# A change to a kernel

A Trainium2 kernel in raw Bass for eight cores. Each change is traced through the code before it is run; then its result is given, and at the end why.

## The inputs

From the reference program:

~~~python
D_MODEL = 1024
BATCH = 1
SEQ = 1024
DEPTH = 1
ATT_HEADS = 16
ATT_KV_HEADS = 4
ATT_HEAD_DIM = 64
ATT_WINDOW = 128
ATT_BLOCK = 128
ROPE_THETA = 10000.0
MLSTM_HEADS = 4
MLSTM_V_DIM = D_MODEL // MLSTM_HEADS
MLSTM_QK_DIM = MLSTM_V_DIM // 2
MLSTM_CHUNK = 128
MLSTM_CONV = 4
D_FF = 2816
RMS_EPS = 1e-5
ATT_Q_W = ATT_HEADS * ATT_HEAD_DIM
ATT_KV_W = ATT_KV_HEADS * ATT_HEAD_DIM
ML_QK_W = MLSTM_HEADS * MLSTM_QK_DIM
ML_V_W = MLSTM_HEADS * MLSTM_V_DIM
SPLITS = (ATT_Q_W, ATT_KV_W, ATT_KV_W, ML_QK_W, ML_QK_W, ML_V_W, ML_V_W,
          MLSTM_HEADS, MLSTM_HEADS, D_MODEL, D_MODEL)
IN_PROJ_W = sum(SPLITS)
kernel_name = "hybrid_swa_sink_mlstm_macaron"
_drawn_inputs = setup_inputs
def setup_inputs(seed: int = 0) -> dict:
    key = jax.random.key(seed)
    ks = jax.random.split(key, 24)
    f32 = jnp.float32
    def nrm(k, shape, scale):
        return jax.random.normal(k, shape, f32) * scale
    def gain(k, shape):
        return 1.0 + 0.02 * jax.random.normal(k, shape, f32)
    L = DEPTH
    return {
        "x": jax.random.normal(ks[0], (BATCH, SEQ, D_MODEL), f32),
        "ffn1_norm": gain(ks[1], (L, D_MODEL)),
        "ffn1_w_gate": nrm(ks[2], (L, D_MODEL, D_FF), D_MODEL ** -0.5),
        "ffn1_w_up": nrm(ks[3], (L, D_MODEL, D_FF), D_MODEL ** -0.5),
        "ffn1_w_down": nrm(ks[4], (L, D_FF, D_MODEL), D_FF ** -0.5),
        "mix_norm": gain(ks[5], (L, D_MODEL)),
        "w_in": nrm(ks[6], (L, D_MODEL, IN_PROJ_W), D_MODEL ** -0.5),
        "b_i": nrm(ks[7], (L, MLSTM_HEADS), 0.1),
        "b_f": jnp.linspace(3.0, 6.0, MLSTM_HEADS, dtype=f32)[None, :] + nrm(ks[8], (L, MLSTM_HEADS), 0.1),
        "attn_sinks": nrm(ks[9], (L, ATT_HEADS), 1.0),
        "conv_w": nrm(ks[10], (L, MLSTM_CONV, 2 * ML_QK_W), MLSTM_CONV ** -0.5),
        "conv_b": nrm(ks[11], (L, 2 * ML_QK_W), 0.01),
        "head_norm": gain(ks[12], (L, ML_V_W)),
        "w_att": nrm(ks[13], (L, ATT_Q_W, D_MODEL), ATT_Q_W ** -0.5),
        "w_mlstm": nrm(ks[14], (L, ML_V_W, D_MODEL), ML_V_W ** -0.5),
        "w_out": nrm(ks[15], (L, D_MODEL, D_MODEL), D_MODEL ** -0.5),
        "ffn2_norm": gain(ks[16], (L, D_MODEL)),
        "ffn2_w_gate": nrm(ks[17], (L, D_MODEL, D_FF), D_MODEL ** -0.5),
        "ffn2_w_up": nrm(ks[18], (L, D_MODEL, D_FF), D_MODEL ** -0.5),
        "ffn2_w_down": nrm(ks[19], (L, D_FF, D_MODEL), D_FF ** -0.5),
        "final_norm": gain(ks[20], (D_MODEL,)),
    }
def setup_inputs(seed=0):
    import zlib
    import numpy as np
    out = dict(_drawn_inputs(seed))
    spreads = {}
    factors = {'ffn1_norm': 5.741,
     'mix_norm': 5.124,
     'b_i': 64.0,
     'attn_sinks': 64.0,
     'conv_b': 64.0,
     'head_norm': 176.139,
     'ffn2_norm': 27.091,
     'final_norm': 25.673}
    for name, (base, spread) in spreads.items():
        noise = np.random.default_rng([zlib.crc32(name.encode()), seed]).standard_normal(out[name].shape)
        drawn = base * np.exp(spread * noise) if base else spread * noise
        out[name] = __import__('jax').numpy.asarray(drawn.astype(out[name].dtype))
    for name, factor in factors.items():
        out[name] = (out[name] * factor).astype(out[name].dtype)
    return out
~~~

## The kernel

This version passes the check below. Parts that the changes do not touch are left out, as marked.

~~~python
from contextlib import ExitStack
import numpy as np
import concourse.bass as bass
from concourse import mybir
from concourse.alu_op_type import AluOpType as ALU
ACT = mybir.ActivationFunctionType
F32 = mybir.dt.float32
F32R = mybir.dt.float32r
CORES = 8
P = 128
D = 1024
S = 1024
KT = D // P
HALF = 512
F = 2816
FT = F // P
PAIRS = FT // 2
# ... lines 18 to 25 left out
OWN = slice(S - P, S)
# ... lines 27 to 34 left out
KH = KT // 2
# ... lines 36 to 44 left out
UNIT_OF = {pj: n for n, pj in enumerate(SEQ)}
BLOCK_OF = {"11": 1, "12": 2, "21": 3, "22": 4, "11 again": 1, "12 again": 2, 1: 1, 2: 2, 4: 4, 5: 5, 6: 1, 7: 3, 3: 2}
WARM = 7
DOWN_ORDER = (4, 5, 7, 6, 1, 3, 2)
# ... lines 49 to 56 left out
ALL_TOKENS, EARLY, LATE = slice(0, S), slice(0, HALF), slice(HALF, S)
# ... lines 58 to 60 left out
U_GATES = FFN_UNITS
U_KM = U_GATES + 1
U_QM = U_KM + 1
U_MIX = U_QM + MH
U_KV = U_MIX + MH - 1 + KT
U_O = U_KV + KT // 2
U_GA = U_O + KT
U_V = U_GA + KT
U_ATT = U_V + KT
U_GM = U_ATT + KT
U_ML = U_GM + KT
# ... lines 72 to 77 stand in the diff
RAW, MID_RAW, KEYS_RAW, LATE_RAW, STATE_RAW, LAST_RAW = 4, 2, 1, 4, 2, 4
KEYS_SLOT = RAW + MID_RAW
LATE_SLOT = KEYS_SLOT + KEYS_RAW
STATE_SLOT = LATE_SLOT + LATE_RAW
LAST_SLOT = STATE_SLOT + STATE_RAW
MERGE_SLOT = LAST_SLOT + LAST_RAW
HEADS_SLOT = MERGE_SLOT + 1
GAIN_SLOT = HEADS_SLOT + 2
DECAY_SLOT = GAIN_SLOT + 1
HEAD_GAIN_SLOT = DECAY_SLOT + 1
RAW_SLOTS = HEAD_GAIN_SLOT + 1
SLOTS, MID_SLOTS, LATE_SLOTS = 3, 2, 4
AHEAD = 5
# ... lines 91 to 113 left out
def slots_of_units(*groups, last=None):
    slots, last = {}, dict(last or {})
    for n in range(FFN_UNITS, N_UNITS):
# ... lines 117 to 164 left out
def hybrid_chunk(nc, up_stream, down_stream, w_stream, x_rows, x_t, cols, ident_d, sinks, rope_d, mask_d, mask_big, chunk_mask,
                 head_gain, final_gain, hidden_d, out):
    with ExitStack() as ctx:
# ... lines 168 to 207 left out
        w_hi = [at_w(f"w_hi{i}", [P, D], F32R) for i in range(SLOTS)]
        w_lo = [at_w(f"w_lo{i}", [P, D], F32R) for i in range(SLOTS)]
# ... lines 210 to 229 left out
        small = {n: keep(n, [P, MH]) for n in ("dn", "rn", "hss", "hroot", "hr", "hs", "scl")}
        one = {n: keep(n, [P, 1]) for n in ("ss2", "ss3", "turn2", "root2", "r2", "s2", "rstd2", "turn")}
# ... lines 232 to 266 left out
        def tiles_at(name, *offsets):
            return [region(at, keep_base)(f"{name}{i}", [P, D]) for i, at in enumerate(offsets)]
# ... lines 269 to 274 left out
        hid_raw = [t for i, at in enumerate((h_base + 6 * tile_bytes, h_base + 7 * tile_bytes, m_base + tile_bytes, m_base))
                   for take in [region(at, keep_base)] for t in [take(f"hid_raw{2 * i + h}", [P, HALF]) for h in range(2)]]
        hid_in = [region(at, keep_base)(f"hid_in{i}", [P, 2, HALF], F32R)
                  for i, at in enumerate((m_base + 2 * tile_bytes, extra_base, extra_base + tile_bytes, c_base))]
# ... lines 279 to 295 left out
        w_hi += [at_h(f"w_hi_mid{i}", [P, D], F32R) for i in range(MID_SLOTS)]
        w_lo += [at_h(f"w_lo_mid{i}", [P, D], F32R) for i in range(MID_SLOTS)]
# ... lines 298 to 349 left out
        x2 = at_ra("x2", [P, D])
        o_t = at_ra("o_t", [P, D])
# ... lines 352 to 354 left out
        f_hi = at_x("f_hi", [P, FT, P], F32R)
        f_lo = at_x("f_lo", [P, FT, P], F32R)
        sil = [at_x(f"sil{i}", [P, HALF]) for i in range(2)]
        hid = [at_x(f"hid{i}", [P, HALF]) for i in range(2)]
        at_h = region(h_base, m_base)
        w_hi += [at_h(f"w_hi_late{i}", [P, D], F32R) for i in range(LATE_SLOTS)]
        w_lo += [at_h(f"w_lo_late{i}", [P, D], F32R) for i in range(LATE_SLOTS)]
        at_m = region(m_base, w_base)
        w_raw += [at_m(f"w_raw_late{i}", [P, D]) for i in range(LATE_RAW)]
        for i, tile in enumerate((lo_tile + 2, lo_tile + 3, hi_tile + 4, hi_tile + 5, lo_tile + 4, lo_tile + 5)):
            w_raw.append(over_window(tile)(f"w_raw_last{i}", [P, D]))
        for i, tile in enumerate((lo_tile + 0, hi_tile + 6, hi_tile + 7, lo_tile + 6, lo_tile + 7, lo_tile + 1)):
            w_raw.append(over_window(tile)(f"w_raw_read{i}", [P, D]))
        ps = [e(nc.psum_tensor(f"ps{i}", [P, S], F32)) for i in range(4)]
# ... lines 369 to 379 left out
        (s_whi, s_wlo, s_unit) = [sem(n) for n in ("s_whi", "s_wlo", "s_unit")]
# ... lines 381 to 383 left out
        b = {n: sem("b_" + n) for n in (
# ... lines 385 to 393 left out
            "y_turned", "y_hi", "y_lo", "x2", "x2_squares", "token_root", "token_rstd", "x2_turned",
            "x2_hi", "x2_lo", "silu2", "hid", "hid_turned", "f_hi", "f_lo", "x3", "x3_squares", "x3_sum",
            "x3_gained", "out_a", "out_b", "stored", "dve_step")}
        split_slots = slots_of_units((SLOTS, -1, 0, N_UNITS), (MID_SLOTS, -1, U_QM, U_KV + 2),
                                     (LATE_SLOTS, -1, U_V + 3, N_UNITS),
                                     last={n % SLOTS: n for n in range(ALL_UNITS - 3, ALL_UNITS)})
        raw_slots = slots_of_units((RAW, -1, 0, N_UNITS), (MID_RAW, -1, U_QM + 2, U_KV + 2),
                                   (KEYS_RAW, -1, U_O + 4, U_OUT),
                                   (LATE_RAW, U_V + 6, U_V + 7, N_UNITS), (STATE_RAW, U_ATT + 2, U_ATT + 3, N_UNITS),
                                   (LAST_RAW, U_GA + 6, U_GA + 7, U_ATT, U_GM + 7, U_GM + 8, N_UNITS),
                                   (1, U_O + 5, U_O + 6, U_GM + 4), (2, U_V + 2, U_V + 3, U_GM),
                                   (1, U_V + 2, U_V + 3, U_D2), (1, U_ATT + 5, U_ATT + 6, N_UNITS),
                                   (1, U_ATT, U_ATT + 1, N_UNITS))
        def slot(n):
            return split_slots[n]
# ... lines 409 to 430 left out
        def done(n):
            if n < UP_UNITS:
                return s_unit, n + 1
            if n < ALL_UNITS:
                i, u = divmod(n - UP_UNITS, DOWN_GROUPS)
                return s_unit, UP_UNITS + PAIRS * i + min(2 * u + 2, PAIRS)
            return s_unit, UP_UNITS + PAIRS * len(DOWN_ORDER) + n - ALL_UNITS + 1
# ... lines 438 to 443 left out
        def load_unit(sp, n):
# ... lines 445 to 460 left out
            elif RAW <= raw(n) < KEYS_SLOT:
                sp.wait_ge(*done(ALL_UNITS - 1))
# ... lines 463 to 467 left out
            elif raw(n) >= STATE_SLOT:
                sp.wait_ge(*done(U_V + KT - 1))
            elif raw(n) >= LATE_SLOT:
                sp.wait_ge(*done(U_V + KT // 2 - 1))
            sp.dma_start(w_raw[raw(n)][:], w_stream[n - FFN_UNITS]).then_inc(s_w[raw(n)], 16)
        def split_hi(act, n):
            act.wait_ge(s_w[raw(n)], 16 * loads[n])
            if split_before[n] is not None:
                act.wait_ge(*done(split_before[n]))
            elif slot(n) < SLOTS:
                act.wait_ge(*done(ALL_UNITS - 1 - (ALL_UNITS - 1 - slot(n)) % SLOTS))
            elif SLOTS <= slot(n) < SLOTS + MID_SLOTS:
                act.wait_ge(*done(ALL_UNITS - 1))
            elif slot(n) >= SLOTS + MID_SLOTS:
                act.wait_ge(b["kh_step"], STEPS)
            nc.scalar.copy(w_hi[slot(n)][:], w_raw[raw(n)][:]).then_inc(s_whi, 1)
# ... lines 484 to 489 left out
        def split_lo(dve, n):
            dve.wait_ge(s_whi, n + 1)
            nc.vector.tensor_tensor(w_lo[slot(n)][:], w_raw[raw(n)][:], w_hi[slot(n)][:].bitcast(F32),
                                    ALU.subtract).then_inc(s_wlo, 1)
# ... lines 494 to 496 left out
        def dve_splits(dve, first, end):
            for n in range(first, end):
                split_lo(dve, n)
        def ready(pe, n):
            pe.wait_ge(s_wlo, n + 1)
        def products(pe, n, targets, ks=D_ORDER, last=True):
# ... lines 503 to 508 left out
            if last:
                mm.then_inc(s_unit, 1)
# ... lines 511 to 513 left out
        def row_products(pe, n, o, hi, lo, k, last):
# ... lines 515 to 519 left out
            mm.then_inc(s_unit, 1)
        def pair_products(pe, n, o, hi, lo, k0, last):
            for kk in range(2):
                k = k0 + kk
                for i, (a, wt) in enumerate(((hi, w_hi), (lo, w_hi), (hi, w_lo))):
                    mm = nc.tensor.matmul(o, a[:, k, :], wt[slot(n)][:, kk * HALF:(kk + 1) * HALF],
                                          start=(k == 0 and i == 0), stop=(k == last and i == 2))
            mm.then_inc(s_unit, 1)
# ... lines 528 to 531 left out
        def pe_square_sums(pe):
            pe.wait_ge(s_acc, len(NORM_STEPS))
            for j in range(KT):
                mm = nc.tensor.matmul(ps[2][:, j:j + 1], sqacc[:, j * P:(j + 1) * P], ones[:], start=True, stop=True,
                                      skip_group_check=True)
# ... lines 537 to 544 left out
        def act_norm(act, j):
# ... lines 546 to 548 left out
            nc.scalar.activation(ra_hi[:, d, t], x[:, d, t], ACT.Copy, scale=col[:, g:g + 1]).then_inc(s_ahi, 1)
            if j == 0:
                nc.scalar.activation(sqacc[:], x[:, d, :], ACT.Square).then_inc(s_acc, 1)
            else:
# ... lines 553 to 555 left out
                nc.scalar.activation(squares_at(j), x[:, d, t], ACT.Square).then_inc(s_sq, 1)
# ... lines 557 to 571 left out
        def dve_square_sum(dve, j):
# ... lines 573 to 575 left out
            nc.vector.tensor_tensor(sqacc[:, t], sqacc[:, t], squares_at(j), ALU.add).then_inc(s_acc, 1)
        def dve_rsqrt(dve, out_t, rec, sv, root_t, ss, inv_n, step, tally):
            nc.vector.reciprocal(rec, root_t).then_inc(step, 1)
            nc.vector.tensor_scalar(sv, ss, inv_n, EPS, ALU.mult, ALU.add).then_inc(step, 1)
# ... lines 580 to 584 left out
            nc.vector.tensor_scalar(sv, sv, -0.5, 1.5, ALU.mult, ALU.add).then_inc(step, 1)
            dve.wait_ge(step, tally.up())
            return nc.vector.tensor_tensor(out_t, rec, sv, ALU.mult)
        def dve_token_rsqrt(dve, norm, tally):
            step = b["dve_step"]
            rec, sv = one["r2"][:], one["s2"][:]
            nc.vector.tensor_scalar(sv, one["ss2"][:], 1.0 / D, EPS, ALU.mult, ALU.add).then_inc(step, 1)
            dve.wait_ge(b["token_root"], norm)
            nc.vector.reciprocal(rec, one["root2"][:]).then_inc(step, 1)
# ... lines 594 to 596 left out
            nc.vector.tensor_scalar(sv, sv, -0.5, 1.5, ALU.mult, ALU.add).then_inc(step, 1)
            dve.wait_ge(step, tally.up())
            nc.vector.tensor_tensor(one["rstd2"][:], rec, sv, ALU.mult).then_inc(b["token_rstd"], 1)
# ... lines 600 to 638 left out
        def window_hi(act, n):
# ... lines 640 to 654 left out
            if n >= SLOTS:
                act.wait_ge(*done(n - SLOTS))
            src, width = left_operand(n)
            nc.scalar.copy(w_hi[n % SLOTS][:, 0:width], src[:, 0:width]).then_inc(s_whi, 1)
        def window_lo(dve, n):
# ... lines 660 to 663 left out
            nc.vector.tensor_tensor(w_lo[n % SLOTS][:, 0:width], src[:, 0:width],
                                    w_hi[n % SLOTS][:, 0:width].bitcast(F32), ALU.subtract).then_inc(s_wlo, 1)
        def dve_s1(dve, p):
# ... lines 667 to 671 left out
            nc.vector.tensor_tensor(raw_tile(p, 5)[:], raw_tile(p, 3)[:], raw_tile(p, 4)[:],
                                    ALU.add).then_inc(f["w_sum"], 1)
# ... lines 674 to 693 left out
        def stored(engine, p, *products):
            for k in [store_of(p, j) for j in products]:
                engine.wait_ge(s_store[k % STORE_SLOTS], 16 * (k // STORE_SLOTS + 1))
        def act_m1_out(act, p):
            act.wait_ge(s_unit, UNIT_OF[p, 1] + 1)
# ... lines 699 to 706 left out
        def act_m6_out(act, p):
            act.wait_ge(s_unit, UNIT_OF[p, 6] + 1)
# ... lines 709 to 715 left out
        def act_m5_out(act, p):
            act.wait_ge(s_unit, UNIT_OF[p, 5] + 1)
# ... lines 718 to 722 left out
        def dve_plain(dve, p, c):
            half = int(c[1]) - 1
            dve.wait_ge(s_unit, len(PLAIN_UNITS) * p + PLAIN_DONE[c])
# ... lines 726 to 749 left out
        def dve_c11(dve, p):
            dve.wait_ge(*taken(p, "m1"))
            dve.wait_ge(s_unit, UNIT_OF[p, 2] + 1)
            nc.vector.tensor_tensor(gu11[p][:], gu11[p][:], two(ps[1]), ALU.add).then_inc(f["c"], 1)
        def dve_c22(dve, p):
            dve.wait_ge(*taken(p, "m5"))
            dve.wait_ge(s_unit, UNIT_OF[p, 7] + 1)
            nc.vector.tensor_tensor(gu22[p][:], gu22[p][:], two(chain(p)), ALU.add).then_inc(f["c"], 1)
        def dve_c12(dve, p):
            dve.wait_ge(*taken(p, "m6"))
            dve.wait_ge(s_unit, UNIT_OF[p, 3] + 1)
            nc.vector.tensor_tensor(gu12[p][:], gu12[p][:], two(ps[2]), ALU.add).then_inc(f["c"], 1)
# ... lines 762 to 770 left out
        def act_gate21(act, p):
            act.wait_ge(s_unit, UNIT_OF[p, 4] + 1)
# ... lines 773 to 845 left out
        def act_squares(act, t):
            act.wait_ge(s_x[t], 32)
            nc.scalar.activation(rows_in[t][:], rows_in[t][:], ACT.Square,
                                 accum_out=ss1[t // KH][:, t % KH:t % KH + 1]).then_inc(s_sq, 1)
# ... lines 850 to 924 left out
        def up_product(pe, n):
# ... lines 926 to 936 left out
            mm.then_inc(s_unit, 1)
        def plain_product(pe, p, at):
# ... lines 939 to 958 left out
            if last:
                mm.then_inc(s_unit, 1)
# ... lines 961 to 1168 left out
        def sp_store(sp, p, j):
            k = store_of(p, j)
            source, value = hidden_of(p, j)
# ... lines 1172 to 1174 left out
            sp.dma_start(hidden_d[j - 1, p], source).then_inc(s_store[k % STORE_SLOTS], 16)
# ... lines 1176 to 1282 left out
        def hidden_hi(act, n):
            for k in hidden_range(n):
                act.wait_ge(s_hid[k % HIDDEN_SLOTS], 16 * (k // HIDDEN_SLOTS + 3))
                if k >= SPLIT_SLOTS:
                    act.wait_ge(s_unit, UP_UNITS + k - SPLIT_SLOTS + 1)
                elif k == 0:
                    act.wait_ge(*done(UNIT_OF[PAIRS - 1, 7]))
# ... lines 1290 to 1298 left out
        def pe_down(pe):
            for n in range(UP_UNITS, ALL_UNITS):
# ... lines 1301 to 1311 left out
                for p in range(2 * u, min(2 * u + 2, PAIRS)):
# ... lines 1313 to 1315 left out
                    for m in range(KH):
                        w = slice(p % 2 * HALF + m * P, p % 2 * HALF + (m + 1) * P)
                        for a, (wt, hl) in enumerate(((w_hi, 0), (w_hi, 1), (w_lo, 0))):
                            mm = nc.tensor.matmul(down_out(i, m), wt[n % SLOTS][:, w], h[:, hl, :],
                                                  start=(p == 0 and a == 0), stop=(p == PAIRS - 1 and a == 2),
                                                  skip_group_check=True)
                    mm.then_inc(s_unit, 1)
        def both_halves(t):
            return t.rearrange("p (h t) -> p h t", h=2)
        def dve_add(dve, target, i, m, wide):
            source = down_out(i, m)
            if wide:
                source, target = source.unsqueeze(1).to_broadcast([P, 2, HALF]), both_halves(target)
            nc.vector.scalar_tensor_tensor(target, source, 0.5, target, ALU.mult, ALU.add).then_inc(s_xadd, 1)
        def dve_adds(dve, i, m):
            j = DOWN_ORDER[i]
            lo, hi = slice(0, HALF), slice(HALF, S)
            if m == 0:
                dve.wait_ge(s_unit, UP_UNITS + PAIRS * (i + 1))
# ... lines 1335 to 1406 left out
        def sp_down_raw(sp, what, u):
            tile = (raw_a, raw_b, raw_c, raw_d)[what][u]
            quarter = (3, 2, 0, 1)[what]
            if what == 0:
                sp.wait_ge(*(done(UNIT_OF[PAIRS - 1, 1]) if u < 4 else (s_wlo, UP_UNITS)))
            else:
                if what == 1:
                    sp.wait_ge(*done(UNIT_OF[PAIRS - 1, 2 if u < 4 else 3]))
                elif what == 2:
                    sp.wait_ge(*done(UP_UNITS - 1))
                else:
                    sp.wait_ge(*done(UNIT_OF[PAIRS - 1, 5]))
# ... lines 1419 to 1421 left out
        def sp_hidden(sp, k):
# ... lines 1423 to 1427 left out
            elif k < 4:
                sp.wait_ge(*done(UNIT_OF[PAIRS - 1, 6]))
            else:
                sp.wait_ge(*done(UNIT_OF[PAIRS - 1, 7]))
            stored = store_of(p, DOWN_ORDER[i])
            sp.wait_ge(s_store[stored % STORE_SLOTS], 16 * (stored // STORE_SLOTS + 1))
# ... lines 1434 to 1495 left out
        def pe_project(pe):
# ... lines 1497 to 1516 left out
            gates(D_ORDER[KH:], EARLY).then_inc(s_unit, 1)
# ... lines 1518 to 1522 left out
            keys(D_ORDER[KH + 2:], early).then_inc(s_unit, 1)
            for c in range(MH):
# ... lines 1525 to 1539 left out
                mm.then_inc(s_unit, 1)
# ... lines 1541 to 1557 left out
            for u in range(KT // 2):
# ... lines 1559 to 1568 left out
                mm.then_inc(s_unit, 1)
# ... lines 1570 to 1588 left out
        def turn_window(pe, s):
# ... lines 1590 to 1598 left out
            for i, o in enumerate(turned(s)):
                for t in range(2):
                    k, block = 2 * p + t, slice(c * P, (c + 1) * P)
                    source = ra[:, i, k, block].bitcast(F32) if p == 0 else window_sum[k][:, block]
                    mm = nc.tensor.transpose(o[:, t * P:(t + 1) * P], source, ident[:])
            mm.then_inc(b["h_cols"], 1)
        def pe_state(pe):
# ... lines 1606 to 1647 left out
            def state(k):
# ... lines 1649 to 1656 left out
                mm.then_inc(s_unit, 1)
# ... lines 1658 to 1745 left out
        def act_attention(act, at):
# ... lines 1747 to 1752 left out
            for i in range(HALF_GROUPS):
                a = i % 2
                if at == scores_at(i) + 1:
                    act.wait_ge(b["neg_max"], i + 1)
                    for bb in range(2):
                        h = 2 * i + bb
                        p = sm[a][:, bb * 2 * P:(bb + 1) * 2 * P]
                        nc.scalar.activation(p, p, ACT.Exp, bias=nm[:, h:h + 1], scale=HD ** -0.5,
                                             accum_out=rs[:, h:h + 1]).then_inc(b["exp"], 1)
# ... lines 1762 to 1773 left out
        def dve_attention(dve, at):
            step = b["dve_step"]
            for i in reversed(range(HALF_GROUPS)):
                a = i % 2
                q = slice(2 * i, 2 * i + 2)
                if at == scores_at(i):
# ... lines 1780 to 1783 left out
                    for bb in range(2):
                        h, c = 2 * i + bb, slice(bb * 2 * P, (bb + 1) * 2 * P)
                        nc.vector.tensor_tensor_reduce(sm[a][:, c], att_bank(i)[:, c], mk[:], 1.0, sink8[:, h:h + 1],
                                                       ALU.add, ALU.max, mx[:, h:h + 1]).then_inc(b["masked"], 1)
# ... lines 1788 to 1790 left out
                    nc.vector.tensor_tensor(sn[:, q], sinkc[:, q], nm[:, q], ALU.add).then_inc(b["sink_less_max"], 1)
                if at == scores_at(i) + 2:
                    dve.wait_ge(b["exp"], 3 * (i + 1))
                    nc.vector.tensor_tensor(rd[:, q], rs[:, q], es[:, q], ALU.add).then_inc(step, 1)
# ... lines 1795 to 1809 left out
        def act_project(act):
            act_splits(act, U_QM, U_QM + MH - 1)
            act_root2(act)
            act.wait_ge(*done(U_GATES))
# ... lines 1814 to 1846 left out
            nc.scalar.activation(yq[:], yq[:], ACT.Copy, scale=float(DK) ** -0.5).then_inc(b["queries"], 1)
# ... lines 1848 to 1863 left out
            act.wait_ge(*done(U_KV - 1))
# ... lines 1865 to 1881 left out
            act.wait_ge(*done(U_O - 1))
# ... lines 1883 to 1895 left out
        def act_state(act):
# ... lines 1897 to 1901 left out
            for s in range(STEPS):
# ... lines 1903 to 1925 left out
                for gate, n in ((sg_o, U_O), (sg_a, U_GA)):
                    if gate_unit(s) == n + KT - 1:
                        act.wait_ge(b["own_lo"], 1)
                        act.wait_ge(*done(n + KT - 1))
# ... lines 1930 to 1946 left out
            act.wait_ge(*done(U_V + KT - 1))
# ... lines 1948 to 1952 left out
        def conv(dve, dst, src, first, c, kind):
            t0 = C_CONV + (2 * c + kind) * 5
            dve.wait_ge(b["first_tap"], convs.n // 3 + 1)
            for t in (2, 1, 0):
                if t < 2:
                    dve.wait_ge(b["conv"], convs.n)
                nc.vector.scalar_tensor_tensor(dst, src(first + t), col[:, t0 + t:t0 + t + 1], dst, ALU.mult,
                                               ALU.add).then_inc(b["conv"], 1)
                convs.up()
        def dve_project(dve):
# ... lines 1963 to 1967 left out
            nc.vector.tensor_tensor(rz[:], ps[0][0:32 + MH, :], r_tt[:], ALU.add).then_inc(b["evacuated"], 1)
# ... lines 1969 to 1973 left out
            nc.vector.tensor_scalar(rz_f, rz_f, col[32:32 + MH, C_BF:C_BF + 1], None,
                                    ALU.add).then_inc(b["gate_biased"], 1)
            dve.wait_ge(s_const2, 16 * N_CONST2)
            nc.vector.scalar_tensor_tensor(chunk(rz_i), chunk(rz_i), col[0:MH, C_BI:C_BI + 1],
                                           cmask[:, 1, :].unsqueeze(2).to_broadcast([MH, NB, P]), ALU.add,
                                           ALU.add).then_inc(step, 1)
# ... lines 1980 to 1984 left out
            def keys_out(c):
                dve.wait_ge(*done(km_unit(c)))
# ... lines 1987 to 1993 left out
            def queries_out(c):
                dve.wait_ge(*done(U_QM + c))
                nc.vector.tensor_copy(zqm[:, c, :], qm_out(c)[:, 1]).then_inc(step, 1)
                dve.wait_ge(step, steps.up())
                nc.vector.tensor_tensor(zqm[:, c, :], qm_out(c)[:, 0], zqm[:, c, :], ALU.add).then_inc(step, 1)
# ... lines 1999 to 2002 left out
            split_lo(dve, km_unit(1))
# ... lines 2004 to 2006 left out
            dve_splits(dve, q_unit(0), q_unit(1) + 1)
            queries_out(2)
            queries_out(3)
            split_lo(dve, km_unit(2))
# ... lines 2011 to 2016 left out
            nc.vector.tensor_tensor_scan(r_b[:], r_d[:], r_f[:], 0.0, ALU.mult, ALU.add).then_inc(step, 1)
# ... lines 2018 to 2024 left out
            nc.vector.tensor_tensor_scan(m_rows[:], r_shift[:], rows[0:MH, :], 0.0, ALU.add,
                                         ALU.max).then_inc(b["rows"], 1)
            keys_out(1)
            dve_splits(dve, q_unit(2), km_unit(3) + 1)
            keys_conv(1)
            dve.wait_ge(b["rows"], 1)
            nc.vector.tensor_tensor(r_mp[:], m_rows[:, S - P - 1:S - P], r_ends[:, PRE - 1:PRE],
                                    ALU.add).then_inc(step, 1)
            nc.vector.tensor_copy(r_e[:, PRE - 1:PRE], r_ends[:, PRE - 1:PRE]).then_inc(step, 1)
            dve.wait_ge(step, steps.up(2))
            for c in reversed(range(PRE - 1)):
                nc.vector.tensor_tensor(r_e[:, c:c + 1], r_e[:, c + 1:c + 2], r_ends[:, c:c + 1],
                                        ALU.add).then_inc(step, 1)
# ... lines 2038 to 2040 left out
            nc.vector.tensor_tensor(chunk(rows[32:32 + MH, :])[:, 0:PRE, :], chunk(rows[0:MH, :])[:, 0:PRE, :],
                                    r_e[:].unsqueeze(2).to_broadcast([MH, PRE, P]), ALU.add).then_inc(step, 1)
# ... lines 2043 to 2046 left out
            nc.vector.tensor_tensor(rows[96:96 + MH, OWN], m_rows[:, OWN], r_b[:, OWN], ALU.add).then_inc(b["rows"], 1)
            nc.vector.tensor_scalar(sink8[:], sinkc[:], HD ** 0.5, None, ALU.mult).then_inc(step, 1)
            steps.up()
            dve_splits(dve, q_unit(4), q_unit(5) + 1)
            keys_out(2)
            dve_splits(dve, q_unit(6), q_unit(7) + 1)
            keys_conv(2)
            keys_out(3)
            dve_splits(dve, U_KV, U_KV + 2)
# ... lines 2056 to 2059 left out
            dve_splits(dve, U_KV + 2, U_KV + 4)
            for c in range(4):
                dve_weigh(dve, c)
                if c == 1:
                    split_lo(dve, U_O)
# ... lines 2065 to 2084 left out
        def pool_rows(pool):
            chunk = lambda t: t.rearrange("h (c l) -> h c l", l=P)
            pool.wait_ge(*done(ALL_UNITS - 1))
# ... lines 2088 to 2094 left out
        def pool_keys(pool):
            for c in range(PRE):
                pool.wait_ge(b["keys_weighed"], c + 1)
                pool.wait_ge(b["key_sum"], c + 1)
                nc.gpsimd.tensor_tensor(ksum[:], ksum[:], kwf[c % 2][:], ALU.add).then_inc(b["key_sum"], 1)
        def dve_rope_q(dve, half):
# ... lines 2101 to 2116 left out
            nc.vector.tensor_tensor(zh, zh, th, ALU.add).then_inc(b["q_rope"], 1)
        def dve_rope_k(dve, t):
# ... lines 2119 to 2134 left out
            nc.vector.tensor_tensor(kdup[:, t], zk3.unsqueeze(2).to_broadcast([P, KV_HEADS, 2, HD]),
                                    kt.rearrange("p j a d -> p j (a d)").unsqueeze(2)
                                    .to_broadcast([P, KV_HEADS, 2, HD]), ALU.add).then_inc(b["k_rope"], 1)
# ... lines 2138 to 2147 left out
        def dve_add_parts(dve, k):
            dve.wait_ge(b["own_hi"], 1)
            dve.wait_ge(*done(U_O - 1))
            t = slice(0, S - P)
            nc.vector.tensor_tensor(window_sum[k][:, t], ra_hi[:, k, t].bitcast(F32),
                                    ra_lo[:, k, t].bitcast(F32), ALU.add).then_inc(s_added, 1)
        def dve_state(dve):
# ... lines 2155 to 2159 left out
            for s in range(STEPS):
# ... lines 2161 to 2170 left out
                if gate_split(LO_STEPS, s) is not None and s % 3 == 0:
                    split_lo(dve, gate_split(LO_STEPS, s))
# ... lines 2173 to 2179 left out
                if gate_split(LO_STEPS, s) is not None and s % 3 != 0:
                    split_lo(dve, gate_split(LO_STEPS, s))
                if s % PRE == PRE - 1:
                    take_sums(s // PRE)
                if s in V_SPLITS:
                    split_lo(dve, U_V + V_SPLITS.index(s))
            for k in range(KT):
                dve_attention(dve, STEPS + k)
                dve_splits(dve, *value_splits(k))
                if k == 1:
                    dve.wait_ge(b["spread"], 1)
                    nc.vector.tensor_tensor(dmt[:].rearrange("p (h l) -> p h l", h=MH),
                                            ps[1][:, HALF:].rearrange("p (h l) -> p h l", h=MH),
                                            mbig[:].unsqueeze(1).to_broadcast([P, MH, P]),
                                            ALU.add).then_inc(b["decay_masked"], 1)
# ... lines 2195 to 2205 left out
        def pe_own(pe):
# ... lines 2207 to 2232 left out
            def pairs(unit, o, hi, lo, half, us):
                for u in range(*us):
                    n = unit(half, u)
                    ready(pe, n)
                    pair_products(pe, n, o[:, half * HALF:(half + 1) * HALF], hi, lo, 2 * u, KT - 1)
# ... lines 2238 to 2242 left out
            def turn_x2(half):
                pe.wait_ge(b["x2"], half + 1)
                pe.wait_ge(*((b["x2_lo"], 4) if half else (b["y_lo"], 2)))
                for t in range(4 * half, 4 * half + 4):
                    mm = nc.tensor.transpose(x2_turned(t), x2[:, t * P:(t + 1) * P], ident[:])
# ... lines 2248 to 2263 left out
            def turn_hidden(blk):
                pe.wait_ge(b["hid"], blk + 1)
                if blk >= 2:
                    pe.wait_ge(b["f_lo"], blk - 1)
# ... lines 2268 to 2290 left out
            for u in range(KT // 2):
                n = f2_unit(F2_BLOCKS, u)
                ready(pe, n)
                for kk in range(2):
                    k = 2 * u + kk
                    for i, (a, wt) in enumerate(((x2_hi, w_hi), (x2_lo, w_hi), (x2_hi, w_lo))):
                        for t in range(2):
                            w0 = (2 * kk + t) * F2_REST
                            mm = nc.tensor.matmul(o[:, t * HALF:t * HALF + F2_REST], a[:, k, :],
                                                  wt[slot(n)][:, w0:w0 + F2_REST],
                                                  start=(k == 0 and i == 0), stop=(k == KT - 1 and i == 2))
                mm.then_inc(s_unit, 1)
            turn_hidden(F2_BLOCKS - 1)
            for half in range(2):
                for u in range(FT // 2):
                    if half == 0 and u == 2:
                        turn_hidden(F2_BLOCKS)
                    if half == 0 and u % 2 == 0:
# ... lines 2309 to 2315 stand in the diff
            nc.scalar.copy(nd[:].rearrange("p h v -> p (h v)"), ps[1][:]).then_inc(b["nd"], 1)
            act_splits(act, U_GM + 1, U_GM + 2)
            act.wait_ge(b["rn"], 1)
            act.wait_ge(b["nd"], 1)
            for h in range(MH):
                nc.scalar.activation(hm[:, h, :], nd[:, h, :], ACT.Square, scale=small["rn"][:, h:h + 1],
                                     accum_out=small["hss"][:, h:h + 1]).then_inc(b["squares"], 1)
            split_hi(act, U_GM + 2)
            act.wait_ge(b["squares"], MH)
            nc.scalar.activation(small["hroot"][:], small["hss"][:], ACT.Sqrt, bias=col[:, C_EPS:C_EPS + 1],
                                 scale=1.0 / DV).then_inc(b["h_root"], 1)
# ... lines 2327 to 2330 left out
            act.wait_ge(*done(U_GM + KT - 1))
# ... lines 2332 to 2336 left out
            def take_x2(half):
                act.wait_ge(b["x2_turned"], half + 1)
                for t in range(4 * half, 4 * half + 4):
                    g = C_GAIN + 2 * KT + t
                    nc.scalar.activation(x2_hi[:, t, :], x2_turned(t), ACT.Copy,
# ... lines 2342 to 2350 left out
            act.wait_ge(b["x2"], 2)
            nc.scalar.activation(ym[:], x2[:], ACT.Square, accum_out=one["ss2"][:]).then_inc(b["x2_squares"], 1)
            act_splits(act, U_F2 + 7, U_F2 + 9)
            act.wait_ge(b["x2_squares"], 1)
            nc.scalar.activation(one["root2"][:], one["ss2"][:], ACT.Sqrt, bias=col[:, C_EPS:C_EPS + 1],
                                 scale=1.0 / D).then_inc(b["token_root"], 1)
            nxt = U_F2 + 9
            for blk in range(F2_BLOCKS + 1):
                width = HALF if blk < F2_BLOCKS else F2_REST
                last = f2_last(blk)
                act_splits(act, nxt, last + AHEAD)
                nxt = last + AHEAD
                if blk >= 2:
                    act.wait_ge(b["hid"], blk - 1)
                act.wait_ge(*done(last))
                act.wait_ge(b["token_rstd"], 1)
                nc.scalar.activation(sil[blk % 2][:, 0:width], ps[2 + blk % 2][:, 0:width], ACT.Silu,
                                     scale=one["rstd2"][:]).then_inc(b["silu2"], 1)
                if blk >= 1:
                    act_hidden(act, blk - 1)
            act_splits(act, nxt, U_D2 + AHEAD)
# ... lines 2372 to 2389 stand in the diff
            return o, slice(4 * blk, 4 * blk + tiles)
        def act_hidden(act, blk):
            o, f = hidden_tiles(blk)
            act.wait_ge(b["hid_turned"], blk + 1)
            nc.scalar.copy(f_hi[:, f, :].rearrange("p t q -> p (t q)"), o).then_inc(b["f_hi"], 1)
        def dve_hidden_lo(dve, blk):
            o, f = hidden_tiles(blk)
            dve.wait_ge(b["f_hi"], blk + 1)
            nc.vector.tensor_tensor(f_lo[:, f, :].rearrange("p t q -> p (t q)"), o,
                                    f_hi[:, f, :].rearrange("p t q -> p (t q)").bitcast(F32),
                                    ALU.subtract).then_inc(b["f_lo"], 1)
        def dve_own(dve):
            step = b["dve_step"]
            dve_splits(dve, U_ATT + 6, U_GM + 1)
            dve.wait_ge(b["den"], 1)
            den = ps[0][:, 0:MH]
            nc.vector.tensor_tensor(small["dn"][:], den, cb[:, PRE, 3, :], ALU.max).then_inc(step, 1)
            dve.wait_ge(step, steps.up())
            nc.vector.scalar_tensor_tensor(small["dn"][:], den, -1.0, small["dn"][:], ALU.mult,
                                           ALU.max).then_inc(step, 1)
            dve.wait_ge(step, steps.up())
            nc.vector.reciprocal(small["rn"][:], small["dn"][:]).then_inc(b["rn"], 1)
            dve_splits(dve, U_GM + 1, U_GM + 3)
            dve.wait_ge(b["h_root"], 1)
            dve_rsqrt(dve, small["scl"][:], small["hr"][:], small["hs"][:], small["hroot"][:], small["hss"][:],
                      1.0 / DV, step, steps).then_inc(step, 1)
            dve.wait_ge(step, steps.up())
            nc.vector.tensor_tensor(small["scl"][:], small["scl"][:], small["rn"][:],
                                    ALU.mult).then_inc(b["h_scale"], 1)
            dve_splits(dve, U_GM + 3, U_GM + 6)
            dve.wait_ge(*done(U_ATT + KT - 1))
# ... lines 2421 to 2423 left out
            dve_splits(dve, U_GM + 6, U_ML + 1)
# ... lines 2425 to 2428 left out
            def merge(half):
                c = slice(half * HALF, (half + 1) * HALF)
                dve.wait_ge(*done(ml_unit(half, 3)))
# ... lines 2432 to 2435 left out
                nc.vector.tensor_tensor(y[:, c], y[:, c], ym[:, c], ALU.add).then_inc(b["y"], 1)
            def merge_lo(half):
                dve.wait_ge(b["y_hi"], half + 1)
                t = slice(4 * half, 4 * half + 4)
# ... lines 2440 to 2443 left out
            def residual(half):
                c = slice(half * HALF, (half + 1) * HALF)
                dve.wait_ge(*done(out_unit(half, 3)))
                nc.vector.tensor_tensor(x2[:, c], ps[0][:, c], x1t[:, c], ALU.add).then_inc(b["x2"], 1)
# ... lines 2448 to 2454 left out
            dve_splits(dve, U_ML + 1, U_OUT - 1)
            merge(0)
            dve_splits(dve, U_OUT - 1, U_OUT + 1)
            merge_lo(0)
            dve_splits(dve, U_OUT + 1, U_OUT + 3)
            merge(1)
            dve_splits(dve, U_OUT + 3, U_OUT + 5)
            merge_lo(1)
            dve_splits(dve, U_OUT + 5, U_F2)
            residual(0)
            split_lo(dve, U_F2)
            x2_low(0)
            residual(1)
            dve_splits(dve, U_F2 + 1, U_F2 + 5)
            x2_low(1)
            dve_splits(dve, U_F2 + 5, U_F2 + 9)
# ... lines 2471 to 2474 left out
            for blk in range(F2_BLOCKS + 1):
                width = HALF if blk < F2_BLOCKS else F2_REST
                last = f2_last(blk)
                dve_splits(dve, nxt, last + AHEAD)
                nxt = last + AHEAD
                if blk >= 2:
                    dve.wait_ge(b["hid_turned"], blk - 1)
                dve.wait_ge(b["silu2"], blk + 1)
                nc.vector.scalar_tensor_tensor(hid[blk % 2][:, 0:width], ps[2 + blk % 2][:, HALF:HALF + width],
                                               one["rstd2"][:], sil[blk % 2][:, 0:width], ALU.mult,
                                               ALU.mult).then_inc(b["hid"], 1)
                if blk >= 1:
# ... lines 2487 to 2515 stand in the diff
            pool.wait_ge(s_hgain, 16)
            nc.gpsimd.tensor_tensor(sg_o[:], sg_o[:], hgain[:], ALU.mult).then_inc(b["gated_gain"], 1)
            pool.wait_ge(b["h_scale"], 1)
            pool.wait_ge(b["squares"], MH)
            pool.wait_ge(b["gated_gain"], 1)
            nc.gpsimd.tensor_tensor(hm[:], nd[:], small["scl"][:].unsqueeze(2).to_broadcast([P, MH, DV]),
                                    ALU.mult).then_inc(b["h"], 1)
            pool.wait_ge(b["h"], 1)
            hh = hm[:].rearrange("p h v -> p (h v)")
            nc.gpsimd.tensor_tensor(hh, hh, sg_o[:], ALU.mult).then_inc(b["h_gated"], 1)
        block = e(nc.Block())
        @block.sync
        def _(sp):
            sp_up(sp)
            sp_down(sp)
            for n in range(U_GATES, U_F2):
                if n == U_V:
                    sp.wait_ge(b["kh_step"], PRE)
                    sp.wait_ge(b["own_lo"], 1)
                    sp.dma_start(hgain[:], head_gain).then_inc(s_hgain, 16)
                load_unit(sp, n)
            for n in range(U_F2, N_UNITS):
                if n == U_D2 + FT // 2:
# ... lines 2539 to 2548 stand in the diff
            pe.wait_ge(s_ones, 1)
            pe_up(pe)
            pe_down(pe)
            pe_project(pe)
            pe_state(pe)
            pe_own(pe)
        @block.scalar
        def _(act):
            act_up(act)
            act_down(act)
# ... lines 2559 to 2581 left out
    both = np.stack([g, u])
# ... lines 2583 to 2599 left out
def ffn_chunk_stream(gate, up, down):
    blocks = []
    for blk in range(F2_BLOCKS):
        c = slice(blk * HALF, (blk + 1) * HALF)
        blocks.append(row_tiles(np.concatenate([gate[:, c], up[:, c]], axis=1)))
    blocks[0:2] = [blk[r:r + 4] for r in (0, 4) for blk in blocks[0:2]]
    c = slice(F2_BLOCKS * HALF, F)
# ... lines 2607 to 2634 left out
    before = np.where(m > l, 0.0, -BIG)
# ... lines 2636 to 2638 left out
    for core in range(CORES):
# ... lines 2640 to 2660 left out
~~~

## The check

Each version is built for the chip and then run in the instruction-level simulator with its race detector on. The run must end, and the outputs must be finite and agree with the reference within bounds. A version can fail by a data race, a semaphore race, a deadlock, NaN or inf, wrong values, a read of memory that it has not written, or a refusal by the build. The simulator fills memory that was never written with NaN and refuses most reads of bytes that still belong to an earlier tile.

## Change 1, to the kernel above

~~~diff
--- before.py
+++ after.py
@@ -72,6 +72,9 @@
 U_OUT = U_ML + KT
 U_F2 = U_OUT + KT
 F2_BLOCKS = F // HALF
+LAST_PARTS = (slice(0, HALF), slice(HALF, HALF + HALF // 2), slice(HALF + HALF // 2, D))
+ACT_OUT = slice(0, 3 * P)
+DVE_OUT = slice(3 * P, D)
 F2_REST = F - F2_BLOCKS * HALF
 U_D2 = U_F2 + KT * F2_BLOCKS + KT // 2
 N_UNITS = U_D2 + FT
@@ -2309,7 +2312,18 @@
                         pe.wait_ge(b["f_lo"], u // 2 + 1)
                     n = U_D2 + FT // 2 * half + u
                     ready(pe, n)
-                    pair_products(pe, n, ps[0][:, half * HALF:(half + 1) * HALF], f_hi, f_lo, 2 * u, FT - 1)
+                    if n < N_UNITS - 1:
+                        pair_products(pe, n, ps[0][:, half * HALF:(half + 1) * HALF], f_hi, f_lo, 2 * u,
+                                      FT - 1 - 2 * half)
+            for part in LAST_PARTS[1:]:
+                for kk in range(2):
+                    k = FT - 2 + kk
+                    w = slice(kk * HALF + part.start - HALF, kk * HALF + part.stop - HALF)
+                    for i, (a, wt) in enumerate(((f_hi, w_hi), (f_lo, w_hi), (f_hi, w_lo))):
+                        mm = nc.tensor.matmul(ps[0][:, part], a[:, k, :], wt[slot(N_UNITS - 1)][:, w], start=False,
+                                              stop=(kk == 1 and i == 2), skip_group_check=True)
+                mm.then_inc(s_unit, 1)
+        last_sums = one["ss3"][:], small["hss"][:, 0:1], one["ss2"][:]
         def act_own(act):
             act_splits(act, U_ATT + 6, U_GM + 1)
             act.wait_ge(b["num"], 1)
@@ -2372,18 +2386,21 @@
             act_hidden(act, F2_BLOCKS)
             act_splits(act, U_D2 + AHEAD, N_UNITS)
             nc.scalar.activation(one["turn2"][:], ones[:], ACT.Sqrt)
-            for half in range(2):
-                c = slice(half * HALF, (half + 1) * HALF)
-                act.wait_ge(b["x3"], half + 1)
-                nc.scalar.activation(sil[half][:], x2[:, c], ACT.Square,
-                                     accum_out=one["ss2" if half else "ss3"][:]).then_inc(b["x3_squares"], 1)
+            for i, c in enumerate(LAST_PARTS):
+                act.wait_ge(b["x3"], i + 1)
+                if i == 2:
+                    act.wait_ge(b["x3_squares"], 1)
+                nc.scalar.activation(sil[i % 2][:, 0:c.stop - c.start], x2[:, c], ACT.Square,
+                                     accum_out=last_sums[i]).then_inc(b["x3_squares"], 1)
             act.wait_ge(b["x3_sum"], 1)
             nc.scalar.activation(one["root2"][:], one["ss2"][:], ACT.Sqrt, bias=col[:, C_EPS:C_EPS + 1],
                                  scale=1.0 / D).then_inc(b["token_root"], 1)
             act.wait_ge(b["x3_gained"], 1)
             act.wait_ge(b["token_rstd"], 2)
-            nc.scalar.activation(o_t[:, 0:HALF], o_t[:, 0:HALF], ACT.Copy,
+            nc.scalar.activation(o_t[:, ACT_OUT], o_t[:, ACT_OUT], ACT.Copy,
                                  scale=one["rstd2"][:]).then_inc(b["out_a"], 1)
+            act.wait_ge(b["out_a"], 1)
+            act.dma_start(out[:, ACT_OUT], o_t[:, ACT_OUT]).then_inc(b["stored"], 16)
         def hidden_tiles(blk):
             tiles = 4 if blk < F2_BLOCKS else F2_REST // P
             o = ps[1][:, (blk % 2) * HALF:(blk % 2) * HALF + tiles * P]
@@ -2487,29 +2504,31 @@
                     dve_hidden_lo(dve, blk - 1)
             dve_splits(dve, nxt, U_D2 + AHEAD)
             dve_hidden_lo(dve, F2_BLOCKS)
-            dve_splits(dve, U_D2 + AHEAD, N_UNITS - 1)
-            def last_residual(half):
-                c = slice(half * HALF, (half + 1) * HALF)
-                dve.wait_ge(*done(U_D2 + FT // 2 * (half + 1) - 1))
+            dve_splits(dve, U_D2 + AHEAD, N_UNITS)
+            def last_residual(i):
+                c = LAST_PARTS[i]
+                if i == 0:
+                    dve.wait_ge(*done(U_D2 + FT // 2 - 1))
+                else:
+                    dve.wait_ge(s_unit, done(N_UNITS - 1)[1] + i - 1)
                 nc.vector.scalar_tensor_tensor(x2[:, c], ps[0][:, c], 0.5, x2[:, c], ALU.mult,
                                                ALU.add).then_inc(b["x3"], 1)
-            def last_gained(half):
-                c = slice(half * HALF, (half + 1) * HALF)
-                dve.wait_ge(b["x3"], half + 1)
+            def last_gained(i):
+                c = LAST_PARTS[i]
+                dve.wait_ge(b["x3"], i + 1)
                 dve.wait_ge(s_gain, 16)
                 nc.vector.tensor_tensor(o_t[:, c], x2[:, c], gain[:, c], ALU.mult).then_inc(b["x3_gained"], 1)
-            last_residual(0)
-            split_lo(dve, N_UNITS - 1)
-            last_gained(0)
-            last_residual(1)
-            last_gained(1)
-            dve.wait_ge(b["x3_squares"], 2)
-            nc.vector.tensor_tensor(one["ss2"][:], one["ss2"][:], one["ss3"][:], ALU.add).then_inc(b["x3_sum"], 1)
+            for i in range(len(LAST_PARTS)):
+                last_residual(i)
+                last_gained(i)
+            dve.wait_ge(b["x3_squares"], 3)
+            nc.vector.scalar_tensor_tensor(one["ss2"][:], last_sums[0], last_sums[1], last_sums[2], ALU.add,
+                                           ALU.add).then_inc(b["x3_sum"], 1)
             dve.wait_ge(b["x3_sum"], 1)
             dve_token_rsqrt(dve, 2, steps)
             dve.wait_ge(b["token_rstd"], 2)
-            dve.wait_ge(b["x3_gained"], 2)
-            nc.vector.tensor_scalar(o_t[:, HALF:], o_t[:, HALF:], one["rstd2"][:], None,
+            dve.wait_ge(b["x3_gained"], 3)
+            nc.vector.tensor_scalar(o_t[:, DVE_OUT], o_t[:, DVE_OUT], one["rstd2"][:], None,
                                     ALU.mult).then_inc(b["out_b"], 1)
         def pool_own(pool):
             pool.wait_ge(b["gate_sigmoids"], 1)
@@ -2539,10 +2558,8 @@
                     sp.wait_ge(s_wlo, last_raw[GAIN_SLOT] + 1)
                     sp.dma_start(gain[:], final_gain).then_inc(s_gain, 16)
                 load_unit(sp, n)
-            for half in range(2):
-                c = slice(half * HALF, (half + 1) * HALF)
-                sp.wait_ge(b["out_b" if half else "out_a"], 1)
-                sp.dma_start(out[:, c], o_t[:, c]).then_inc(b["stored"], 16)
+            sp.wait_ge(b["out_b"], 1)
+            sp.dma_start(out[:, DVE_OUT], o_t[:, DVE_OUT]).then_inc(b["stored"], 16)
             sp.wait_ge(b["stored"], 32)
         @block.tensor
         def _(pe):
~~~

### Trace

1. The diff, hunk by hunk.
   - Constants: `LAST_PARTS` = columns 0:512, 512:768, 768:1024; `ACT_OUT` = 0:384; `DVE_OUT` = 384:1024.
   - PE tail: the last `pair_products` call is replaced by two column passes into `ps[0]`, each incrementing `s_unit`. `last_sums` names `ss3`, `hss[:, 0:1]` and `ss2`.
   - ACT tail: three squares through `sil[i % 2]`, then a scale of 384 columns and a store from the ACT queue.
   - DVE tail: all splits come first, then three residuals and gains, a three-way sum and a scale of 640 columns.
   - SP tail: one store, then `stored` at 32.

2. PE unit arithmetic. `N_UNITS = U_D2 + FT`, with FT = 22.
   - Half 0 runs u = 0..10 over units U_D2..U_D2+10, k = 0..21. Its last k is `FT - 1 - 0` = 21.
   - Half 1 at u = 0 is unit U_D2+11, with k = 0, 1 and start on k = 0. At u = 5 it is k = 10, 11. At u = 9 it is k = 18, 19, with stop at 19.
   - At u = 10, n = N_UNITS-1: `ready` runs and the product is skipped.
   - The new passes take k = 20, 21. For part 1, `w` is 0:256 and then 512:768; for part 2 it is 256:512 and then 768:1024. These are the halves of the two 512-wide weight rows in the tile. No product is missing or doubled.

3. Does `start=False` after a `stop` lose the sum? `ps[0]` is [P, 1024] fp32, or 4096 bytes, which is two banks. Half 1 fills bank columns 512:1024, and its k = 0 start clears and sets their bits. The Trainium skill's PSUM page says that the stop flag has no observable effect and that a matmul without the first flag adds where the bit is set. The group check is skipped. The values accumulate correctly.

4. Semaphore counts. Let v = `done(N_UNITS - 1)[1]`. Part 1 raises `s_unit` to v and part 2 to v+1. DVE waits for `done(U_D2 + 10)` at i = 0, v at i = 1 and v+1 at i = 2. Matmuls complete in order, so each wait names its own pass. No later unit exists to be miscounted.

5. Moved split. Can `dve_splits(dve, U_D2 + AHEAD, N_UNITS)` before `last_residual(0)` deadlock? It needs ACT's `s_whi` at N_UNITS. ACT issues all its splits before waiting for `x3`, and reuse of their slots waits for earlier PE units. Those PE units need only earlier splits and hidden tiles, and `dve_hidden_lo(dve, F2_BLOCKS)` stands before the splits. Nothing in that chain needs `x3`. No cycle is formed.

6. What may DVE read at i = 1, and what is PE writing then?
   - PE code: `for part in LAST_PARTS[1:]` ... `mm.then_inc(s_unit, 1)`.
   - After part 1, PE passes directly into part 2, six matmuls into `ps[0][:, 768:1024]`. There is no wait between the parts.
   - DVE code: `dve.wait_ge(s_unit, done(N_UNITS - 1)[1] + i - 1)`, which is v at i = 1. It then reads `ps[0][:, 512:768]` across all 128 partitions.
   - In bytes per partition, the read is 2048..3071 of `ps[0]` and the write is 3072..4095. Both lie in the second 2 KiB bank and in all four quadrants. The bytes are disjoint but the bank is shared.

7. Does anything order those two accesses? DVE waits only for part 1, and PE waits for nothing from DVE before part 2. The increment to v releases DVE exactly as PE starts the six matmuls. The skill's PSUM page says that a TensorE write beside a VectorE read of one bank and quadrant is a collision, even at disjoint columns. The removed code read 512:1024 only after the final unit, when PE had finished with the bank. This overlap is new and unguarded.

8. The i = 0 read takes columns 0:512, the other bank, after unit U_D2+10 completes. PE then writes only bank columns 512:1024. That access is clean.

9. ACT squares. The widths are 512, 256 and 256, within the 512-wide `sil` tiles. `sil[0]` is written again at i = 2 after `x3_squares` ≥ 1. DVE's last reads of `sil` precede its `x3` increments. `hss[:, 0:1]` was last used in the head norm, whose DVE reads are followed by step waits long before `x3`. `ss2` was last read in the first token norm, and the `x3` chain follows that too.

10. Three-way sum. `scalar_tensor_tensor` takes `ss3`, the pointer scalar `hss[:, 0:1]` and `ss2`, all full-partition fp32 in SBUF, after `x3_squares` ≥ 3. The result is the sum of all three. The operands are legal, start in the same quadrant and have been written.

11. Output. ACT scales 0:384 after `x3_gained` ≥ 1, which covers 0:512. DVE scales 384:1024 after 3. The ranges are disjoint. ACT waits for `out_a` before its DMA, and SP waits for `out_b`. Both DMAs add 16 to `stored`, and the only wait, 32, needs both in full, so mixed engine completions cannot satisfy it early. An ACT-queue DMA is legal and the two cover all 1024 columns.

12. Weighing. Arithmetic, counts, scratch reuse and stores hold. The one fault found is DVE's read of columns 512:768 against PE's unordered writes to 768:1024 of the same bank, present on every schedule as a missing order. The forecast is a PSUM bank conflict. The remaining doubt is whether the detector judges by bank or only by bytes; by bytes the version would pass.

Verdict before the run: it fails with a data race (chance of passing: 32 in 100).

### Result

The version failed with a data race.

~~~text
PsumBankConflict: PSUM bank conflict (core 0): DVE READ(ps0) and the earlier PE WRITE(ps0) both use PSUM bank 1, partitions 0-31, and nothing orders them: the earlier instruction is PE instruction #4533 and engine DVE is only synchronized with PE instructions through #4527.
Prior Instruction I-6574 :  PE Matmult out=[dt.float32@ps0_set+768:[[1024, 128], [1, 256]]] in=[dt.float32r@w_lo2_63_set+768:[[1024, 128], [1, 256]], dt.float32r@f_hi_262_set+2688:[[2816, 128], [1, 128]]] start_tensor_calc=False stop_tensor_calc=True tile_size=(128, 128) tile_position=(0, 0)  update:S[s_unit]++1
Current Instruction I-10350 : DVE TensorScalarPtr wait:S[s_unit]>=295 out=[dt.float32@x2_258_set+512:[[1024, 128], [1, 256]]] in=[dt.float32@ps0_set+512:[[1024, 128], [1, 256]], 0.5, dt.float32@x2_258_set+512:[[1024, 128], [1, 256]]] op0=AluOpType.mult reverse0=False op1=AluOpType.add reverse1=False apply_transpose=False is_tensor_scalar_addr=False is_scalar_tensor_tensor=True is_tensor_tensor_scan=False negate_second_output=False  update:S[b_x3]++1
~~~

## Why change 1 failed

Another version passed the same check. Against the failing version (the hunks that bear on the fault; one other is left out):

~~~diff
--- before.py
+++ after.py
@@ -2315,15 +2316,16 @@
                     if n < N_UNITS - 1:
                         pair_products(pe, n, ps[0][:, half * HALF:(half + 1) * HALF], f_hi, f_lo, 2 * u,
                                       FT - 1 - 2 * half)
-            for part in LAST_PARTS[1:]:
+            for q in range(2):
                 for kk in range(2):
-                    k = FT - 2 + kk
-                    w = slice(kk * HALF + part.start - HALF, kk * HALF + part.stop - HALF)
+                    k, w = FT - 2 + kk, kk * HALF + q * QUARTER_WIDTH
                     for i, (a, wt) in enumerate(((f_hi, w_hi), (f_lo, w_hi), (f_hi, w_lo))):
-                        mm = nc.tensor.matmul(ps[0][:, part], a[:, k, :], wt[slot(N_UNITS - 1)][:, w], start=False,
-                                              stop=(kk == 1 and i == 2), skip_group_check=True)
+                        mm = nc.tensor.matmul(last_out(q), a[:, k, :], wt[slot(N_UNITS - 1)][:, w:w + QUARTER_WIDTH],
+                                              start=(kk == 0 and i == 0), stop=(kk == 1 and i == 2))
                 mm.then_inc(s_unit, 1)
         last_sums = one["ss3"][:], small["hss"][:, 0:1], one["ss2"][:]
+        def last_out(q):
+            return ps[2][:, q * HALF:q * HALF + QUARTER_WIDTH]
         def act_own(act):
             act_splits(act, U_ATT + 6, U_GM + 1)
             act.wait_ge(b["num"], 1)
@@ -2387,7 +2389,7 @@
             act_splits(act, U_D2 + AHEAD, N_UNITS)
             nc.scalar.activation(one["turn2"][:], ones[:], ACT.Sqrt)
             for i, c in enumerate(LAST_PARTS):
-                act.wait_ge(b["x3"], i + 1)
+                act.wait_ge(b["x3"], (1, 3, 4)[i])
                 if i == 2:
                     act.wait_ge(b["x3_squares"], 1)
                 nc.scalar.activation(sil[i % 2][:, 0:c.stop - c.start], x2[:, c], ACT.Square,
@@ -2506,20 +2508,25 @@
             dve_hidden_lo(dve, F2_BLOCKS)
             dve_splits(dve, U_D2 + AHEAD, N_UNITS)
             def last_residual(i):
-                c = LAST_PARTS[i]
-                if i == 0:
-                    dve.wait_ge(*done(U_D2 + FT // 2 - 1))
+                if i < 2:
+                    c, source = slice(i * HALF, (i + 1) * HALF), ps[0][:, i * HALF:(i + 1) * HALF]
+                    dve.wait_ge(*done(U_D2 + FT // 2 * (i + 1) - 1 - i))
                 else:
-                    dve.wait_ge(s_unit, done(N_UNITS - 1)[1] + i - 1)
-                nc.vector.scalar_tensor_tensor(x2[:, c], ps[0][:, c], 0.5, x2[:, c], ALU.mult,
-                                               ALU.add).then_inc(b["x3"], 1)
+                    c, source = LAST_PARTS[i - 1], last_out(i - 2)
+                    dve.wait_ge(s_unit, done(N_UNITS - 1)[1] + i - 2)
+                    dve.wait_ge(b["x3"], 2)
+                nc.vector.scalar_tensor_tensor(x2[:, c], source, 0.5, x2[:, c], ALU.mult, ALU.add).then_inc(b["x3"], 1)
             def last_gained(i):
                 c = LAST_PARTS[i]
-                dve.wait_ge(b["x3"], i + 1)
+                dve.wait_ge(b["x3"], (1, 3, 4)[i])
                 dve.wait_ge(s_gain, 16)
                 nc.vector.tensor_tensor(o_t[:, c], x2[:, c], gain[:, c], ALU.mult).then_inc(b["x3_gained"], 1)
-            for i in range(len(LAST_PARTS)):
-                last_residual(i)
+            last_residual(0)
+            last_gained(0)
+            for i in range(1, len(LAST_PARTS)):
+                if i == 1:
+                    last_residual(1)
+                last_residual(i + 1)
                 last_gained(i)
             dve.wait_ge(b["x3_squares"], 3)
             nc.vector.scalar_tensor_tensor(one["ss2"][:], last_sums[0], last_sums[1], last_sums[2], ALU.add,
~~~

The message reports that DVE reads `ps0` columns 512:768 while PE may still be writing columns 768:1024. Both lie in bank 1.

In the failing code, PE runs `for part in LAST_PARTS[1:]` with six matmuls per part, one `mm.then_inc(s_unit, 1)` after each, and no wait between parts. At i = 1, DVE waits for `done(N_UNITS - 1)[1] + i - 1`, printed as 295, which is part 1 only. That orders DVE after PE #4527. The six matmuls of part 2 end at #4533, the `stop_tensor_calc=True` write at column 768. The kernel before the change waited for its last unit before reading 512:1024, so PE had finished with the bank.

The rule is per bank and quadrant, not per byte. The message and the Trainium skill's PSUM page both state it.

The repair sends the last unit's products to `last_out(q)`, `ps[2][:, q * HALF:...]`, so each quarter has its own bank and begins with `start=True`. DVE reads the second half of `ps[0]` after unit N_UNITS-2, when PE writes only `ps[2]`. It then adds each quarter from a bank that PE has left. The ACT waits follow the new count, `(1, 3, 4)[i]`. This cures the fault.

By the PSUM page, overlapping accesses on a chip raise `PSUM_COLLISION`, and reads mostly return wrong data (not run).

The trace in hindsight. The forecast was right. Steps 6 and 7 decided it: DVE is released after part 1, PE goes straight on to part 2, and both use the second bank of `ps[0]`. Recounted: two values of kk by three operand pairs gives six matmuls, matching #4527 to #4533. Bytes 2048 to 3071 and 3072 to 4095 are correct, and 295 is the step's v.

The result settles the doubt in step 12: the detector judges by bank, since the printed column ranges are disjoint. Step 5 rests partly on left-out lines, because the slot predecessors of the last splits are not printed. No second fault was named.

To carry over. When a product into one PSUM bank is divided into column parts with an increment after each, check whether a reader released by an early part shares the bank with the matmuls of a later part; disjoint columns do not separate them.
